# A change to a kernel

A Trainium2 kernel in Tile. Each change is traced through the code before it is run; then its result is given, and at the end why.

## The inputs

From the reference program:

~~~python
D_MODEL = 2048
BATCH = 1
SEQ = 256
DEPTH = 1
MEM_LEN = 256
MIX_W = D_MODEL
LRU_W = MIX_W // 4
LRU_BLOCKS = 4
LRU_CONV = 4
LRU_C = 8.0
ML_W = 3 * MIX_W // 8
ML_HEADS = 4
ML_DH = ML_W // ML_HEADS
ML_QKV_BLOCK = 4
ML_CONV = 4
ML_CHUNK = 128
MO_W = MIX_W - LRU_W - ML_W
MO_HEADS = 6
MO_DH = MO_W // MO_HEADS
MOBA_BLOCK = 256
MOBA_TOPK = 3
MOBA_Q_CHUNK = 16
XA_HEADS = 4
XA_DH = 128
XA_W = XA_HEADS * XA_DH
RMS_EPS = 1e-6
LN_EPS = 1e-5
NEG_INF = -1e30
SPLIT_SIZES = (LRU_W, LRU_W, ML_W, ML_W, ML_W, ML_HEADS, ML_HEADS, MO_W, MO_W, MO_W, MO_W)
IN_COLS = sum(SPLIT_SIZES)
SPLIT_POINTS = tuple(int(v) for v in np.cumsum(SPLIT_SIZES)[:-1])
kernel_name = "hybrid_lru_mlstm_moba_block"
~~~

The reference program's inputs, by name, type and shape:

~~~text
x: float32 [1, 256, 2048]
mem: float32 [1, 256, 2048]
mix_norm_g: float32 [1, 2048]
w_in: float32 [1, 2048, 6408]
lru_conv_w: float32 [1, 4, 512]
lru_conv_b: float32 [1, 512]
lru_wa: float32 [1, 4, 128, 128]
lru_ba: float32 [1, 512]
lru_wx: float32 [1, 4, 128, 128]
lru_bx: float32 [1, 512]
lru_lambda: float32 [1, 512]
ml_conv_w: float32 [1, 4, 768]
ml_conv_b: float32 [1, 768]
ml_wq: float32 [1, 192, 4, 4]
ml_wk: float32 [1, 192, 4, 4]
ml_wv: float32 [1, 192, 4, 4]
ml_bi: float32 [1, 4]
ml_bf: float32 [1, 4]
ml_norm_g: float32 [1, 768]
w_out: float32 [1, 2048, 2048]
xa_norm_g: float32 [1, 2048]
mem_norm_g: float32 [1, 2048]
xa_wq: float32 [1, 2048, 512]
xa_wkv: float32 [1, 2048, 1024]
xa_wo: float32 [1, 512, 2048]
final_norm_g: float32 [2048]
~~~

## The kernel

This version passes the check below.

~~~python
from collections import deque
from contextlib import ExitStack
import concourse.bass as bass
import concourse.tile as tile
from concourse import mybir
from concourse._compat import with_exitstack
from concourse.masks import make_identity
F32 = mybir.dt.float32
F32R = mybir.dt.float32r
AF = mybir.ActivationFunctionType
OP = mybir.AluOpType
AX = mybir.AxisListType
PSUM = bass.MemoryType.PSUM
T = 256
D = 2048
NK = D // 128
ML_DH = 192
RMS_EPS = 1e-6
LN_EPS = 1e-5
SLOPES = [0.25, 0.0625, 0.015625, 0.00390625, 0.5, 0.125]
DH_SCALE = 128 ** -0.5
ML_SCALE = ML_DH ** -0.5
O_LX, O_LZ, O_U, O_O, O_Z, O_IF, O_Q, O_K, O_V, O_MZ = (
    0, 512, 1024, 1792, 2560, 3328, 3336, 4104, 4872, 5640)
def _cols(*starts):
    return [(s, 128) for s in starts]
def _t(off, *tiles):
    return [off + 128 * i for i in tiles]
GROUPS = [
    ("lx", "w_in", "W", "x", _cols(*_t(O_LX, 0, 1, 2, 3))),
    ("u0", "w_in", "W", "x", _cols(*_t(O_U, 0, 1, 2, 3))),
    ("u1", "w_in", "W", "x", _cols(*_t(O_U, 4, 5), *_t(O_LZ, 0, 1))),
    ("o0", "w_in", "X", "x", [(O_O, 384), (O_IF, 8)]),
    ("o1", "w_in", "X", "x", [(O_O + 384, 384)]),
    ("q0", "w_in", "W", "x", _cols(*_t(O_LZ, 2, 3), *_t(O_Q, 0, 1))),
    ("q1", "w_in", "W", "x", _cols(*_t(O_Q, 2, 3, 4, 5))),
    ("k0", "w_in", "W", "x", _cols(*_t(O_K, 0, 1, 2, 3))),
    ("k1", "w_in", "W", "x", _cols(*_t(O_K, 4, 5), *_t(O_Z, 0, 1))),
    ("v0", "w_in", "X", "x", [(O_V, 384)]),
    ("v1", "w_in", "X", "x", [(O_V + 384, 384)]),
    ("z0", "w_in", "W", "x", _cols(*_t(O_Z, 2, 3, 4, 5))),
    ("z1", "w_in", "W", "x", _cols(*_t(O_MZ, 0, 1, 2, 3))),
    ("z2", "w_in", "W", "x", _cols(*_t(O_MZ, 4, 5))),
    ("out0", "w_out", "X", "y", [(0, 512)]),
    ("out1", "w_out", "X", "y", [(512, 512)]),
    ("out2", "w_out", "X", "y", [(1024, 512)]),
    ("out3", "w_out", "X", "y", [(1536, 512)]),
    ("ck", "xa_wkv", "W", "m", _cols(0, 128, 256, 384)),
    ("cq", "xa_wq", "X", "h", [(0, 512)]),
    ("cv", "xa_wkv", "X", "m", [(512, 512)]),
    ("wo0", "xa_wo", "X", "c", [(0, 512)]),
    ("wo1", "xa_wo", "X", "c", [(512, 512)]),
    ("wo2", "xa_wo", "X", "c", [(1024, 512)]),
    ("wo3", "xa_wo", "X", "c", [(1536, 512)]),
]
VEC = [("mix_g", 16), ("xa_g", 16), ("mem_g", 16), ("cw", 16), ("cb", 4), ("ba", 4), ("bx", 4),
       ("lam", 4), ("mcw", 24), ("mcb", 6), ("ng", 6), ("wq", 24), ("wk", 24), ("wv", 24), ("bif", 8)]
VO = {}
_n = 0
for _name, _w in VEC:
    VO[_name] = _n
    _n += _w
NV = _n
def _chunks():
    out, off = [], 0
    for g, (name, mat, kind, act, cols) in enumerate(GROUPS):
        n = sum(c for _, c in cols)
        nk = 4 if mat == "xa_wo" else NK
        for j in range(nk // 2):
            out.append((g, j, n, off))
            off += 2 * 128 * n
    return out, off
CHUNKS, WS_SIZE = _chunks()
@with_exitstack
def kernel_body(ctx: ExitStack, tc: tile.TileContext, xT, memT, x, mem, ws, vec_d, lw_d, fg_d, out):
    nc = tc.nc
    V, S, P, G = nc.vector, nc.scalar, nc.tensor, nc.gpsimd
    cst = ctx.enter_context(tc.tile_pool(name="cst", bufs=1))
    acts = ctx.enter_context(tc.tile_pool(name="acts", bufs=16))
    wraw = ctx.enter_context(tc.tile_pool(name="wraw", bufs=4))
    whl = ctx.enter_context(tc.tile_pool(name="whl", bufs=6))
    stage = ctx.enter_context(tc.tile_pool(name="stage", bufs=2))
    wk = ctx.enter_context(tc.tile_pool(name="wk", bufs=1))
    bdp = ctx.enter_context(tc.tile_pool(name="bdp", bufs=2))
    sm = ctx.enter_context(tc.tile_pool(name="sm", bufs=1))
    accp = ctx.enter_context(tc.tile_pool(name="accp", bufs=2, space=PSUM))
    psp = ctx.enter_context(tc.tile_pool(name="psp", bufs=4, space=PSUM))
    ctx.enter_context(tc.manual_schedule())
    RAW_BUFS, SPLIT_AHEAD = 4, 4
    nps = [0]
    def ps():
        nps[0] += 1
        return psp.tile([128, 512], F32, tag="ps", name=f"ps{nps[0]}")
    def big(tag, *shape):
        n = 1
        for s in shape:
            n *= s
        t = wk.tile([128, 1556], F32, tag=f"w{tag}", name=f"w{tag}")
        v = t[:, :n]
        if len(shape) == 2:
            v = v.rearrange("p (a b) -> p a b", a=shape[0])
        elif len(shape) == 3:
            v = v.rearrange("p (a b c) -> p a b c", a=shape[0], b=shape[1])
        return v
    def small(name, *shape):
        t = sm.tile([128, *shape], F32, name=name, tag=name)
        return t
    def tt(out, a, b, op):
        V.tensor_tensor(out, a, b, op)
    def stt(out, a, s, b, op0, op1):
        V.scalar_tensor_tensor(out, a, s, b, op0=op0, op1=op1)
    raw, hi_w, lo_w = {}, {}, {}
    vec = cst.tile([128, NV], F32, name="vec")
    def vc(name, i, n=1):
        return vec[:, VO[name] + i:VO[name] + i + n]
    def load(i):
        if i >= len(CHUNKS):
            return
        g, j, n, off = CHUNKS[i]
        r = wraw.tile([128, 1024], F32, tag="raw", name=f"raw{i}")
        raw[i] = r
        nc.sync.dma_start(r[:, :2 * n], bass.AP(tensor=ws.tensor, offset=ws.offset + off,
                                                ap=[[2 * n, 128], [1, 2 * n]]))
    def split(i):
        if i >= len(CHUNKS):
            return
        g, j, n, off = CHUNKS[i]
        r = raw.pop(i)
        h = whl.tile([128, 1024], F32R, tag="wh", name=f"wh{i}")
        l = whl.tile([128, 1024], F32R, tag="wl", name=f"wl{i}")
        if GROUPS[g][0] == "cq":
            for kk in range(2):
                sl = slice(kk * n, (kk + 1) * n)
                gk = vc("xa_g", 2 * j + kk)
                S.activation(h[:, sl], r[:, sl], AF.Copy, scale=gk)
                stt(l[:, sl], r[:, sl], gk, h[:, sl].bitcast(F32), OP.mult, OP.subtract)
        else:
            S.activation(h[:, :2 * n], r[:, :2 * n], AF.Copy)
            tt(l[:, :2 * n], r[:, :2 * n], h[:, :2 * n].bitcast(F32), OP.subtract)
        hi_w[i], lo_w[i] = h, l
    act_hi = {"x": [None] * 8, "y": [None] * 8, "m": [None] * 8, "h": [None] * 8, "c": [None] * 2}
    act_lo = {"x": [None] * 8, "y": [None] * 8, "m": [None] * 8, "h": [None] * 8, "c": [None] * 2}
    def act_pair(which, j):
        h = acts.tile([128, 512], F32R, tag="ah", name=f"ah_{which}{j}")
        l = acts.tile([128, 512], F32R, tag="al", name=f"al_{which}{j}")
        act_hi[which][j], act_lo[which][j] = h, l
        return h, l
    staged = {}
    def stage_load(which, src, j):
        if which == "x":
            if j % 3 == 0:
                staged["big"] = big(5 + j // 3, 3, 2, 256)
            t = staged["big"][:, j % 3]
        else:
            t = stage.tile([128, 2, 256], F32, tag="st", name=f"st_{which}{j}")
        staged[which, j] = t
        nc.sync.dma_start(t, src[:, 2 * j:2 * j + 2, :])
    def stage_split(which, gname, j):
        t = staged.pop((which, j))
        h, l = act_pair(which, j)
        for kk in range(2):
            sl = slice(kk * 256, kk * 256 + 256)
            gk = vc(gname, 2 * j + kk)
            S.activation(h[:, sl], t[:, kk, :], AF.Copy, scale=gk)
            stt(l[:, sl], t[:, kk, :], gk, h[:, sl].bitcast(F32), OP.mult, OP.subtract)
    def split_pair(which, j, src):
        h, l = act_pair(which, j)
        S.activation(h, src, AF.Copy)
        tt(l, src, h.bitcast(F32), OP.subtract)
    acc = {}
    def mm(i):
        g, j, n, off = CHUNKS[i]
        name, mat, kind, act, cols = GROUPS[g]
        h, l = hi_w.pop(i), lo_w.pop(i)
        if j == 0:
            acc[g] = accp.tile([128, 2, 512], F32, tag="acc", name=f"acc_{name}")
        a = acc[g]
        xh, xl = act_hi[act][j], act_lo[act][j]
        for kk in range(2):
            first = j == 0 and kk == 0
            last = j == 7 and kk == 1
            if kind == "W":
                mv_h, mv_l = xh[:, kk * 256:kk * 256 + 256], xl[:, kk * 256:kk * 256 + 256]
                for m in range(n // 128):
                    o = a[:, m // 2, (m % 2) * 256:(m % 2) * 256 + 256]
                    sl = slice(kk * n + m * 128, kk * n + m * 128 + 128)
                    P.matmul(o, h[:, sl], mv_h, start=first and m % 2 == 0, stop=False, skip_group_check=True)
                    P.matmul(o, h[:, sl], mv_l, start=False, stop=False, skip_group_check=True)
                    P.matmul(o, l[:, sl], mv_h, start=False, stop=last, skip_group_check=True)
            else:
                mh, ml = h[:, kk * n:kk * n + n], l[:, kk * n:kk * n + n]
                for t in range(2):
                    o = a[:, t, :n]
                    sl = slice(kk * 256 + t * 128, kk * 256 + t * 128 + 128)
                    P.matmul(o, xh[:, sl], mh, start=first, stop=False)
                    P.matmul(o, xh[:, sl], ml, start=False, stop=False)
                    P.matmul(o, xl[:, sl], mh, start=False, stop=last)
    for j in range(2):
        stage_load("x", xT, j)
        if j == 0:
            nc.sync.dma_start(vec, vec_d)
        load(j)
    stage_load("x", xT, 2)
    load(2)
    ident = cst.tile([128, 128], F32, name="ident")
    make_identity(nc, ident)
    ones = cst.tile([128, 256], F32, name="ones")
    V.memset(ones, 1.0)
    lw = big(9, 8, 128)
    def iota_dist(tile_ap, base):
        n = tile_ap.shape[-1]
        G.iota(tile_ap, pattern=[[-1, n]], base=base, channel_multiplier=1, allow_small_or_imprecise_dtypes=True)
        G.affine_select(tile_ap, tile_ap, pattern=[[-1, n]], compare_op=OP.is_ge, fill=1e32, base=base,
                        channel_multiplier=1)
    cmask = small("mask", 384)
    dmask = cst.tile([128, 32, 4], F32, name="dmask")
    bd = {}
    def expand(name):
        t = bdp.tile([128, 6, 128], F32, name=f"bd_{name}", tag="bd")
        bd[name] = t
        for c in range(6):
            G.tensor_tensor(t[:, c, :].rearrange("p (b o) -> p b o", o=4), dmask,
                            vc(name, 4 * c, 4)[:, None, :].to_broadcast([128, 32, 4]), OP.mult)
    def late_consts():
        G.memset(cmask, 0.0)
        for sl, n in ((slice(0, 256), 256), (slice(256, 384), 128)):
            G.affine_select(cmask[:, sl], cmask[:, sl], pattern=[[1, n]], compare_op=OP.is_ge, fill=-1e30, base=0,
                            channel_multiplier=-1)
        G.memset(dmask, 1.0)
        G.affine_select(dmask, dmask, pattern=[[-4, 32], [0, 4]], compare_op=OP.is_ge, fill=0.0, base=0,
                        channel_multiplier=1)
        G.affine_select(dmask, dmask, pattern=[[4, 32], [0, 4]], compare_op=OP.is_ge, fill=0.0, base=3,
                        channel_multiplier=-1)
        expand("wq")
        expand("wk")
    half = small("half", 8)
    V.memset(half, -0.5)
    def rstd_of(out_t, ssq, n, eps):
        V.tensor_scalar(out_t, ssq, 1.0 / n, eps, op0=OP.mult, op1=OP.add)
        w = out_t.shape[-1]
        G.tensor_tensor(out_t, out_t, half[:, :w], OP.pow)
    def log1p(out_t, e, name):
        n = e.shape[-1]
        s, q, s2 = small(name + "_s", n), small(name + "_q", n), small(name + "_s2", n)
        V.tensor_scalar(q, e, 2.0, None, op0=OP.add)
        V.reciprocal(q, q)
        tt(s, e, q, OP.mult)
        tt(s2, s, s, OP.mult)
        V.tensor_scalar(q, s2, 1.0 / 15.0, None, op0=OP.mult)
        for c in (13, 11, 9, 7, 5, 3):
            stt(q, q, 1.0 / c, s2, OP.add, OP.mult)
        stt(q, q, 1.0, s, OP.add, OP.mult)
        V.tensor_scalar(out_t, q, 2.0, None, op0=OP.mult)
    sp8, nsp8 = small("sp8", 4), small("nsp8", 4)
    def softplus_lam():
        lam = vc("lam", 0, 4)
        e, m = small("sp_e", 4), small("sp_m", 4)
        stt(e, lam, -1.0, lam, OP.mult, OP.max)
        S.activation(e, e, AF.Exp, scale=-1.0)
        log1p(sp8, e, "sp")
        V.tensor_scalar(m, lam, -1.0, 0.0, op0=OP.mult, op1=OP.max)
        tt(sp8, sp8, m, OP.add)
        V.tensor_scalar(sp8, sp8, 8.0, None, op0=OP.mult)
        V.tensor_scalar(nsp8, sp8, -1.0, None, op0=OP.mult)
    rstd = {}
    rrow = {}
    def stats(which, src, tags):
        ssq = small(f"ssq_{which}", 2, 2)
        tiles = []
        for t in range(2):
            for hf in range(2):
                p = big(tags[2 * t + hf], 1024)
                nc.sync.dma_start(p, src[t * 128:t * 128 + 128, hf * 1024:hf * 1024 + 1024])
                tiles.append((t, hf, p))
        if which == "m":
            yield
        for t, hf, p in tiles:
            S.activation(p, p, AF.Square, accum_out=ssq[:, t, hf:hf + 1])
            yield
        r = small(f"rstd_{which}", 2)
        rstd[which] = r
        tt(r, ssq[:, :, 0], ssq[:, :, 1], OP.add)
        rstd_of(r, r, D, RMS_EPS)
        yield
        d = small("yt", 512)[:, :256].rearrange("p (a b) -> p a b", a=2)
        for t in range(2):
            V.tensor_scalar(d[:, t, :], ident, r[:, t:t + 1], None, op0=OP.mult)
        yield
        p = ps()
        P.matmul(p[:, :256], ones[:, :128], d.rearrange("p a b -> p (a b)"), start=True, stop=True)
        rr = small("rrow", 256)
        rrow[which] = rr
        S.activation(rr, p[:, :256], AF.Copy)
    def rb(which):
        return rrow[which][:, None, :].to_broadcast([128, 2, 256])
    def bank(a, b):
        return a[:, b, :].rearrange("p (a b) -> p a b", a=2)
    L = {}
    def lru_evac(a):
        xp = big(1, 4, 259)
        L["xp"] = xp
        V.memset(xp[:, :, 0:3], 0.0)
        for b in range(2):
            tt(xp[:, 2 * b:2 * b + 2, 3:259], bank(a, b), rb("x"), OP.mult)
        yield
    def lru_core():
        xp = L["xp"]
        xc = big(2, 4, 256)
        for c in range(4):
            S.activation(xc[:, c, :], xp[:, c, 0:256], AF.Identity, scale=vc("cw", 4 * c), bias=vc("cb", c))
            for j in range(1, 4):
                stt(xc[:, c, :], xp[:, c, j:j + 256], vc("cw", 4 * c + j), xc[:, c, :], OP.mult, OP.add)
            yield
        r, ig = big(3, 4, 256), big(4, 4, 256)
        for c in range(4):
            p = ps()
            P.matmul(p[:, :256], lw[:, c, :], xc[:, c, :], start=True, stop=True)
            P.matmul(p[:, 256:], lw[:, 4 + c, :], xc[:, c, :], start=True, stop=True)
            S.activation(r[:, c, :], p[:, :256], AF.Sigmoid, bias=vc("ba", c))
            S.activation(ig[:, c, :], p[:, 256:], AF.Sigmoid, bias=vc("bx", c))
            yield
        aa, th = big(5, 4, 256), big(6, 4, 256)
        for c in range(4):
            S.activation(aa[:, c, :], r[:, c, :], AF.Exp, scale=nsp8[:, c:c + 1])
            S.activation(th[:, c, :], r[:, c, :], AF.Tanh, scale=sp8[:, c:c + 1])
            if c % 2:
                yield
        tt(r, aa, aa, OP.mult)
        yield
        stt(th, r, 1.0, th, OP.add, OP.mult)
        yield
        S.activation(th, th, AF.Sqrt)
        tt(ig, ig, xc, OP.mult)
        yield
        tt(ig, th, ig, OP.mult)
        yield
        for c in range(4):
            V.tensor_tensor_scan(r[:, c, :], aa[:, c, :], ig[:, c, :], 0.0, op0=OP.mult, op1=OP.add)
        L["h"] = r
        yield
    def silu_evac(dst, a, b):
        tt(dst, bank(a, b), rb("x"), OP.mult)
        S.activation(dst, dst, AF.Silu)
    def lru_z(a, b, c):
        if c == 0:
            L["sz"] = big(1, 4, 256)
        silu_evac(L["sz"][:, c:c + 2, :], a, b)
        yield
    def lru_y():
        for j in range(2):
            yt = small("yt", 512)
            tt(yt, L["h"][:, 2 * j:2 * j + 2, :].rearrange("p a b -> p (a b)"),
               L["sz"][:, 2 * j:2 * j + 2, :].rearrange("p a b -> p (a b)"), OP.mult)
            split_pair("y", j, yt)
            yield
    M = {}
    def u_evac(a, b, c):
        if c == 0:
            M["u"] = big(7, 6, 259)
            V.memset(M["u"][:, :, 0:3], 0.0)
        tt(M["u"][:, c:c + 2, 3:259], bank(a, b), rb("x"), OP.mult)
        yield
    def ml_conv():
        u, uc = M["u"], big(8, 6, 256)
        M["uc"] = uc
        for c in range(6):
            S.activation(uc[:, c, :], u[:, c, 0:256], AF.Identity, scale=vc("mcw", 4 * c), bias=vc("mcb", c))
            for j in range(1, 4):
                stt(uc[:, c, :], u[:, c, j:j + 256], vc("mcw", 4 * c + j), uc[:, c, :], OP.mult, OP.add)
            yield
        for c in range(0, 6, 2):
            S.activation(uc[:, c:c + 2, :], uc[:, c:c + 2, :], AF.Silu)
        yield
    def o_evac(a, part):
        if part == 0:
            M["o"] = big(9, 2, 768)
            M["if"] = small("if", 2, 8)
            for t in range(2):
                stt(M["if"][:, t, :], a[:, t, 384:392], rstd["x"][:, t:t + 1], vc("bif", 0, 8), OP.mult, OP.add)
        for t in range(2):
            S.activation(M["o"][:, t, part * 384:part * 384 + 384], a[:, t, :384], AF.Sigmoid,
                         scale=rstd["x"][:, t:t + 1])
        yield
    def ml_gates():
        iff = M["if"]
        lf, e = small("lf", 8), small("lf_e", 8)
        f = iff[:, :, 4:8]
        e3 = e.rearrange("p (a b) -> p a b", a=2)
        lf3 = lf.rearrange("p (a b) -> p a b", a=2)
        stt(e3, f, -1.0, f, OP.mult, OP.max)
        S.activation(e, e, AF.Exp, scale=-1.0)
        log1p(lf, e, "lf")
        stt(lf3, f, 0.0, lf3, OP.min, OP.subtract)
        w = big(6, 6, 256)[:4]
        sel = w[:, 4:6, :].rearrange("p a (b c) -> p (a b) c", b=2)
        M["sel"] = sel
        G.memset(sel, 1.0)
        for h in range(4):
            G.affine_select(sel[:, h, :], sel[:, h, :], pattern=[[0, 128]], compare_op=OP.is_equal, fill=0.0,
                            base=-h, channel_multiplier=1)
        yield
        p = ps()
        for t in range(2):
            P.transpose(p[:4, t * 128:t * 128 + 128], lf3[:, t, :], ident)
            P.transpose(p[:4, 256 + t * 128:256 + t * 128 + 128], iff[:, t, 0:4], ident)
        cb, av, cm, ncm = (w[:, i, :] for i in range(4))
        V.tensor_tensor_scan(cb, ones[:4, :], p[:4, 0:256], 0.0, op0=OP.mult, op1=OP.add)
        tt(av, p[:4, 256:512], cb, OP.subtract)
        V.tensor_tensor_scan(cm, ones[:4, :], av, 0.0, op0=OP.mult, op1=OP.max)
        V.tensor_scalar(ncm, cm, -1.0, None, op0=OP.mult)
        tt(cb, ncm, cb, OP.subtract)
        M["ncm"] = ncm
        yield
        p = ps()
        for t in range(2):
            P.transpose(p[:, t * 8:t * 8 + 4], av[:, t * 128:t * 128 + 128], ident[:4, :4])
            P.transpose(p[:, t * 8 + 4:t * 8 + 8], cb[:, t * 128:t * 128 + 128], ident[:4, :4])
        p3 = p[:, :16].rearrange("p (a b) -> p a b", a=2)
        acol, enb = small("acol", 2, 4), small("enb", 2, 4)
        V.tensor_copy(acol, p3[:, :, 0:4])
        S.activation(enb, p3[:, :, 4:8], AF.Exp)
        M["acol"], M["enb"] = acol, enb
        yield
    def ml_qkv():
        u, uc = M["u"], M["uc"]
        qT, kT, v = big(2, 6, 256), big(5, 6, 256), big(4, 2, 4, 193)
        M["q"], M["k"], M["v"] = qT, kT, v
        V.memset(v[:, :, :, 192:193], 1.0)
        for dst, w, sc in ((qT, "wq", 1.0), (kT, "wk", ML_SCALE)):
            for c in range(0, 6, 2):
                p = ps()
                for cc in range(2):
                    P.matmul(p[:, cc * 256:cc * 256 + 256], bd[w][:, c + cc, :], uc[:, c + cc, :], start=True, stop=True)
                S.activation(dst[:, c:c + 2, :], p.rearrange("p (a b) -> p a b", a=2), AF.Copy, scale=sc)
                yield
            if w == "wq":
                expand("wv")
        for t in range(2):
            for hp in range(2):
                p = ps()
                for c in range(3):
                    P.matmul(p[:, c * 128:c * 128 + 128], u[:, 3 * hp + c, 3 + t * 128:3 + t * 128 + 128],
                             bd["wv"][:, 3 * hp + c, :], start=True, stop=True)
                S.activation(v[:, t, 2 * hp:2 * hp + 2, 0:192], p[:, :384].rearrange("p (a b) -> p a b", a=2), AF.Copy)
            yield
    FULL = [0, 2, 3, 5]
    HALF = [(1, 0), (1, 64), (4, 0), (4, 64)]
    def ml_heads():
        qT, kT, v = M["q"], M["k"], M["v"]
        acol, ncm = M["acol"], M["ncm"]
        hh = big(3, 2, 768)
        M["h"] = hh
        E, Sp, PT, ND = {}, {}, {}, {}
        def scores(h):
            pn = ps()
            P.matmul(pn[:, :256], M["sel"][:, h, :], ncm, start=True, stop=True)
            e = small(f"mo_l{h % 2}", 384)
            E[h] = e
            stt(e[:, :256], pn[:, :256], acol[:, 0, h:h + 1], cmask[:, :256], OP.add, OP.add)
            stt(e[:, 256:], pn[:, 128:256], acol[:, 1, h:h + 1], cmask[:, 256:], OP.add, OP.add)
            S.activation(e, e, AF.Exp)
            p = ps()
            f, (hf, b) = FULL[h], HALF[h]
            for sl, s0, j0 in ((slice(0, 256), 0, 0), (slice(256, 384), 128, 128)):
                P.matmul(p[:, sl], kT[:, f, s0:s0 + 128], qT[:, f, j0:256], start=True, stop=False)
                P.matmul(p[:, sl], kT[b:b + 64, hf, s0:s0 + 128], qT[b:b + 64, hf, j0:256], start=False, stop=True)
            tt(e, p[:, :384], e, OP.mult)
        def values(h):
            e = E[h]
            for t in range(2):
                if h % 2 == 0:
                    ND[t] = ps()
                o = ND[t][:, (h % 2) * 193:(h % 2) * 193 + 193]
                P.matmul(o, e[:, t * 128:t * 128 + 128], v[:, 0, h, :], start=True, stop=t == 0)
                if t:
                    P.matmul(o, e[:, 256:384], v[:, 1, h, :], start=False, stop=True)
        def outputs(hp):
            for t in range(2):
                nd = ND[t][:, :386].rearrange("p (a b) -> p a b", a=2)
                rd = small("ml_rd", 2)
                tt(rd, nd[:, :, 192], M["enb"][:, t, 2 * hp:2 * hp + 2], OP.max)
                stt(rd, nd[:, :, 192], -1.0, rd, OP.mult, OP.max)
                V.reciprocal(rd, rd)
                for hh_ in range(2):
                    h = 2 * hp + hh_
                    sl = slice(h * 192, h * 192 + 192)
                    stt(hh[:, t, sl], nd[:, hh_, 0:192], rd[:, hh_:hh_ + 1], M["o"][:, t, sl], OP.mult, OP.mult)
        for n in range(6):
            if n < 4:
                scores(n)
            yield
            if 1 <= n <= 4:
                values(n - 1)
            yield
            if n in (2, 4):
                outputs(n // 2 - 1)
            yield
    def ml_norm():
        hh = M["h"]
        mv, rs = small("ml_mv", 8, 2), small("ml_rs", 8)
        for t in range(2):
            for h in range(4):
                st = small("ml_st", 6)
                V.bn_stats(st, hh[:, t, h * 192:h * 192 + 192])
                V.bn_aggr(mv[:, 4 * t + h, :], st)
            yield
        V.tensor_scalar(rs, mv[:, :, 1], LN_EPS, None, op0=OP.add)
        G.tensor_tensor(rs, rs, half[:, :8], OP.pow)
        yield
        for t in range(2):
            for h in range(4):
                sl = slice(h * 192, h * 192 + 192)
                i = 4 * t + h
                V.tensor_scalar(hh[:, t, sl], hh[:, t, sl], mv[:, i, 0:1], rs[:, i:i + 1], op0=OP.subtract, op1=OP.mult)
            yield
        hT = big(5, 6, 256)
        M["hT"] = hT
        for c in range(0, 6, 2):
            p = ps()
            for cc in range(2):
                for t in range(2):
                    P.transpose(p[:, cc * 256 + t * 128:cc * 256 + t * 128 + 128],
                                hh[:, t, (c + cc) * 128:(c + cc) * 128 + 128], ident)
            for cc in range(2):
                S.activation(hT[:, c + cc, :], p[:, cc * 256:cc * 256 + 256], AF.Copy, scale=vc("ng", c + cc))
            yield
    def ml_z(a, b, c):
        if c == 0:
            M["sz"] = big(6, 6, 256)
        silu_evac(M["sz"][:, c:c + 2, :], a, b)
        yield
    def gated_y(src, sz, base):
        for j in range(3):
            yt = small("yt", 512)
            tt(yt, src[:, 2 * j:2 * j + 2, :].rearrange("p a b -> p (a b)"),
               sz[:, 2 * j:2 * j + 2, :].rearrange("p a b -> p (a b)"), OP.mult)
            split_pair("y", base + j, yt)
            yield
    B = {}
    def qk_evac(which, tag, a, b, c):
        if c == 0:
            B[which] = big(tag, 6, 256)
        tt(B[which][:, c:c + 2, :], bank(a, b), rb("x"), OP.mult)
        yield
    def v_evac(a, part):
        if part == 0:
            B["v"] = big(9, 2, 768)
        for t in range(2):
            S.activation(B["v"][:, t, part * 384:part * 384 + 384], a[:, t, :384], AF.Copy, scale=rstd["x"][:, t:t + 1])
        yield
    def mo_heads():
        q, k, v = B["q"], B["k"], B["v"]
        dist = small("mask", 384)
        iota_dist(dist[:, :128], 0)
        iota_dist(dist[:, 128:], 128)
        oT = big(1, 6, 256)
        B["o"] = oT
        Lg, PT = {}, {}
        def scores(h):
            p = ps()
            P.matmul(p[:, 0:128], q[:, h, 0:128], k[:, h, 0:128], start=True, stop=True)
            P.matmul(p[:, 128:384], q[:, h, 128:256], k[:, h, :], start=True, stop=True)
            l = small(f"mo_l{h % 2}", 384)
            Lg[h] = l
            stt(l, dist, -SLOPES[h] / DH_SCALE, p[:, :384], OP.mult, OP.add)
            mx, sm_ = small(f"mo_mx{h % 3}", 2), small(f"mo_sm{h % 3}", 2)
            V.reduce_max(mx[:, 0:1], l[:, 0:128], axis=AX.X)
            V.reduce_max(mx[:, 1:2], l[:, 128:384], axis=AX.X)
            V.tensor_scalar(mx, mx, -DH_SCALE, None, op0=OP.mult)
            for t, sl in ((0, slice(0, 128)), (1, slice(128, 384))):
                S.activation(l[:, sl], l[:, sl], AF.Exp, scale=DH_SCALE, bias=mx[:, t:t + 1], accum_out=sm_[:, t:t + 1])
            V.reciprocal(sm_, sm_)
            for t, sl in ((0, slice(0, 128)), (1, slice(128, 384))):
                V.tensor_scalar(l[:, sl], l[:, sl], sm_[:, t:t + 1], None, op0=OP.mult)
        def transposes(h):
            l = Lg[h]
            p = ps()
            for i in range(3):
                P.transpose(p[:, i * 128:i * 128 + 128], l[:, i * 128:i * 128 + 128], ident)
            pt = small(f"mo_p{h % 2}", 384)
            PT[h] = pt
            S.activation(pt, p[:, :384], AF.Copy)
        def values(h):
            pt = PT[h]
            p = ps()
            vs = slice(h * 128, h * 128 + 128)
            P.matmul(p[:, 0:256], v[:, 0, vs], pt[:, 0:256], start=True, stop=False, skip_group_check=True)
            P.matmul(p[:, 128:256], v[:, 1, vs], pt[:, 256:384], start=False, stop=True, skip_group_check=True)
            V.tensor_copy(oT[:, h, :], p[:, 0:256])
        for n in range(8):
            if n < 6:
                scores(n)
            if n >= 2:
                values(n - 2)
            if 1 <= n <= 6:
                transposes(n - 1)
            yield
    def mo_z(a, b, c):
        if c == 0:
            B["sz"] = big(2, 6, 256)
        silu_evac(B["sz"][:, c:c + 2, :], a, b)
        yield
    def mo_y(j0, j1):
        for j in range(j0, j1):
            yt = small("yt", 512)
            tt(yt, B["o"][:, 2 * j:2 * j + 2, :].rearrange("p a b -> p (a b)"),
               B["sz"][:, 2 * j:2 * j + 2, :].rearrange("p a b -> p (a b)"), OP.mult)
            split_pair("y", 5 + j, yt)
            yield
    X1 = {}
    XT_TAGS = (3, 4, 7, 8)
    ssq1 = small("ssq1", 2, 4)
    def x1_load(g):
        X1[g] = big(XT_TAGS[g], 2, 512)
        nc.sync.dma_start(X1[g], bass.AP(tensor=x.tensor, offset=x.offset + g * 512,
                                         ap=[[D, 128], [128 * D, 2], [1, 512]]))
        return
        yield
    def x1_evac(a, g):
        t1 = X1[g]
        for t in range(2):
            tt(t1[:, t, :], a[:, t, :], t1[:, t, :], OP.add)
            junk = small("yt", 512)
            S.activation(junk, t1[:, t, :], AF.Square, accum_out=ssq1[:, t, g:g + 1])
        yield
        for j in range(2):
            p = ps()
            for kk in range(2):
                for t in range(2):
                    P.transpose(p[:, kk * 256 + t * 128:kk * 256 + t * 128 + 128],
                                t1[:, t, (2 * j + kk) * 128:(2 * j + kk) * 128 + 128], ident)
            split_pair("h", 2 * g + j, p)
            yield
    def x1_rstd():
        r = small("rstd_1", 2)
        rstd["1"] = r
        V.reduce_sum(r, ssq1, axis=AX.X)
        rstd_of(r, r, D, RMS_EPS)
        yield
    def mem_prep():
        for j in range(8):
            stage_load("m", memT, j)
            yield
            if j >= 1:
                stage_split("m", "mem_g", j - 1)
                yield
        stage_split("m", "mem_g", 7)
        yield
    C = {}
    def ck_evac(a):
        C["k"] = big(1, 4, 256)
        for b in range(2):
            tt(C["k"][:, 2 * b:2 * b + 2, :], bank(a, b), rb("m"), OP.mult)
        yield
    def cq_evac(a):
        q = big(2, 2, 512)
        for t in range(2):
            S.activation(q[:, t, :], a[:, t, :], AF.Copy, scale=rstd["1"][:, t:t + 1])
        yield
        qT = big(5, 2, 512)
        for t in range(2):
            p = ps()
            for h in range(4):
                P.transpose(p[:, h * 128:h * 128 + 128], q[:, t, h * 128:h * 128 + 128], ident)
            S.activation(qT[:, t, :], p, AF.Copy)
        yield
        pr = [big(6, 4, 256), big(9, 4, 256)]
        for t in range(2):
            mx, sm_ = small(f"ca_mx{t}", 4), small(f"ca_sm{t}", 4)
            for hp in range(2):
                p = ps()
                for hh_ in range(2):
                    h = 2 * hp + hh_
                    P.matmul(p[:, hh_ * 256:hh_ * 256 + 256], qT[:, t, h * 128:h * 128 + 128], C["k"][:, h, :],
                             start=True, stop=True)
                V.reduce_max(mx[:, 2 * hp:2 * hp + 2], p.rearrange("p (a b) -> p a b", a=2), axis=AX.X)
                V.tensor_scalar(mx[:, 2 * hp:2 * hp + 2], mx[:, 2 * hp:2 * hp + 2], -DH_SCALE, None, op0=OP.mult)
                for hh_ in range(2):
                    h = 2 * hp + hh_
                    S.activation(pr[t][:, h, :], p[:, hh_ * 256:hh_ * 256 + 256], AF.Exp, scale=DH_SCALE,
                                 bias=mx[:, h:h + 1], accum_out=sm_[:, h:h + 1])
            V.reciprocal(sm_, sm_)
            for h in range(4):
                V.tensor_scalar(pr[t][:, h, :], pr[t][:, h, :], sm_[:, h:h + 1], None, op0=OP.mult)
            yield
        C["pT"] = [big(2, 4, 2, 128), big(5, 4, 2, 128)]
        for t in range(2):
            for hp in range(2):
                p = ps()
                for i in range(4):
                    h, m = 2 * hp + i // 2, i % 2
                    P.transpose(p[:, i * 128:i * 128 + 128], pr[t][:, h, m * 128:m * 128 + 128], ident)
                S.activation(C["pT"][t][:, 2 * hp:2 * hp + 2, :, :].rearrange("p a b c -> p (a b c)"), p, AF.Copy)
            yield
    def cv_out(a):
        v = big(6, 2, 512)
        for t in range(2):
            S.activation(v[:, t, :], a[:, t, :], AF.Copy, scale=rstd["m"][:, t:t + 1])
        C["oh"], C["ol"] = [], []
        for t in range(2):
            p = ps()
            for h in range(4):
                for m in range(2):
                    P.matmul(p[:, h * 128:h * 128 + 128], v[:, m, h * 128:h * 128 + 128], C["pT"][t][:, h, m, :],
                             start=m == 0, stop=m == 1)
            oh, ol = act_pair("c", t)
            S.activation(oh, p, AF.Copy)
            tt(ol, p, oh.bitcast(F32), OP.subtract)
            C["oh"].append(oh)
            C["ol"].append(ol)
    ssq2 = small("ssq2", 2, 4)
    fgt = []
    def fg_load(tags):
        for i, tag in enumerate(tags):
            t = big(tag, 1024)
            fgt.append(t)
            nc.sync.dma_start(t, bass.AP(tensor=fg_d.tensor, offset=fg_d.offset + i * 1024, ap=[[0, 128], [1, 1024]]))
    def wo_unit(first, g, t):
        p = ps()
        for h in range(4):
            i = first + 2 * g + h // 2
            hw, lw_ = hi_w[i], lo_w[i]
            sl, n = slice(h * 128, h * 128 + 128), (h % 2) * 512
            P.matmul(p, C["oh"][t][:, sl], hw[:, n:n + 512], start=h == 0, stop=False)
            P.matmul(p, C["oh"][t][:, sl], lw_[:, n:n + 512], start=False, stop=False)
            P.matmul(p, C["ol"][t][:, sl], hw[:, n:n + 512], start=False, stop=h == 3)
        x1 = X1[g][:, t, :]
        tt(x1, p, x1, OP.add)
        junk = small("yt", 512)
        S.activation(junk, x1, AF.Square, accum_out=ssq2[:, t, g:g + 1])
    def final(t):
        r = small(f"rstd_2{t}", 1)
        V.reduce_sum(r, ssq2[:, t, :], axis=AX.X)
        rstd_of(r, r, D, RMS_EPS)
        for g in range(4):
            x1 = X1[g][:, t, :]
            gb = fgt[g // 2][:, (g % 2) * 512:(g % 2) * 512 + 512]
            if g % 2 == 0:
                S.activation(x1, x1, AF.Copy, scale=r)
                G.tensor_tensor(x1, x1, gb, OP.mult)
            else:
                stt(x1, x1, r, gb, OP.mult, OP.mult)
            nc.sync.dma_start(out[t * 128:t * 128 + 128, g * 512:g * 512 + 512], x1)
    queue = deque()
    def bg(*gens):
        queue.extend(gens)
    def urgent(*gens):
        for g in reversed(gens):
            queue.appendleft(g)
    def step():
        while queue:
            try:
                next(queue[0])
                return
            except StopIteration:
                queue.popleft()
    def drain():
        while queue:
            step()
    def call(f, *args):
        f(*args)
        yield
    def done(name, a):
        if name == "lx":
            urgent(lru_evac(a))
            bg(call(softplus_lam), lru_core())
        elif name == "u0":
            urgent(u_evac(a, 0, 0), u_evac(a, 1, 2))
        elif name == "u1":
            urgent(u_evac(a, 0, 4), lru_z(a, 1, 0))
            bg(ml_conv(), ml_qkv())
        elif name == "o0":
            urgent(o_evac(a, 0))
            bg(ml_gates())
        elif name == "o1":
            urgent(o_evac(a, 1))
        elif name == "q0":
            urgent(lru_z(a, 0, 2), qk_evac("q", 7, a, 1, 0))
            bg(lru_y(), ml_heads())
        elif name == "q1":
            urgent(qk_evac("q", 7, a, 0, 2), qk_evac("q", 7, a, 1, 4))
        elif name == "k0":
            urgent(qk_evac("k", 8, a, 0, 0), qk_evac("k", 8, a, 1, 2))
            bg(ml_norm())
        elif name == "k1":
            urgent(qk_evac("k", 8, a, 0, 4), ml_z(a, 1, 0))
        elif name == "v0":
            urgent(v_evac(a, 0))
        elif name == "v1":
            urgent(v_evac(a, 1))
            bg(mo_heads())
        elif name == "z0":
            urgent(ml_z(a, 0, 2), ml_z(a, 1, 4))
            bg(gated_y(M["hT"], M["sz"], 2))
        elif name == "z1":
            urgent(mo_z(a, 0, 0), mo_z(a, 1, 2))
            bg(mo_y(0, 2))
        elif name == "z2":
            urgent(mo_z(a, 0, 4))
            bg(mo_y(2, 3), x1_load(0), x1_load(1), stats("m", mem, (5, 6, 9, 1)), x1_load(2), x1_load(3), mem_prep())
        elif name.startswith("out"):
            g = int(name[3])
            urgent(x1_evac(a, g))
            if g == 3:
                bg(x1_rstd())
        elif name == "ck":
            urgent(ck_evac(a))
        elif name == "cq":
            urgent(cq_evac(a))
        elif name == "cv":
            C["acc"] = a
    first_wo = next(i for i, c in enumerate(CHUNKS) if GROUPS[c[0]][0] == "wo0")
    NS = first_wo
    bg(stats("x", x, (1, 2, 3, 4)))
    for j in range(2):
        stage_split("x", "mix_g", j)
        split(j)
    for j in range(3, 8):
        stage_load("x", xT, j)
        if j < 6:
            load(j)
    nc.sync.dma_start(lw, lw_d)
    late_consts()
    nl, nsx = 6, 2
    nsp = 2
    for i in range(NS):
        while nsx < 8 and nsx <= i + 2:
            stage_split("x", "mix_g", nsx)
            nsx += 1
        while nsp <= min(i + SPLIT_AHEAD, 2 * i + 2):
            split(nsp)
            nsp += 1
            while nl < nsp + RAW_BUFS:
                load(nl)
                nl += 1
        mm(i)
        g, j = CHUNKS[i][:2]
        if (j == 7):
            done(GROUPS[g][0], acc.pop(g))
        step()
        if i < 8:
            step()
    drain()
    cv_out(C["acc"])
    fg_load((1, 9))
    while nsp < first_wo + 6:
        split(nsp)
        nsp += 1
        load(nl)
        nl += 1
    wo_unit(first_wo, 0, 0)
    wo_unit(first_wo, 0, 1)
    while nsp < len(CHUNKS):
        split(nsp)
        nsp += 1
    for g in range(1, 4):
        wo_unit(first_wo, g, 0)
    final(0)
    for g in range(1, 4):
        wo_unit(first_wo, g, 1)
    final(1)
def kernel(**inputs):
    import numpy as np
    import concourse.bacc as bacc
    from concourse.bass_utils import run_bass_kernel_spmd
    a = {k: np.asarray(v) for k, v in inputs.items()}
    x, mem = a["x"][0], a["mem"][0]
    def tok_t(m):
        return np.ascontiguousarray(m.T.reshape(NK, 128, T).transpose(1, 0, 2))
    mats = {k: a[k][0] for k in ("w_in", "w_out", "xa_wq", "xa_wkv", "xa_wo")}
    parts = []
    for name, mat, kind, act, cols in GROUPS:
        w = np.concatenate([mats[mat][:, s:s + c] for s, c in cols], axis=1)
        n = w.shape[1]
        w = w.reshape(-1, 2, 128, n).transpose(0, 2, 1, 3)
        parts.append(w.reshape(-1))
    ws = np.concatenate(parts)
    def col(v):
        return v.reshape(-1, 128).T
    def taps(w):
        return w.T.reshape(-1, 128, 4).transpose(1, 0, 2).reshape(128, -1)
    def blocks(w):
        return w.reshape(6, 128, 4).transpose(1, 0, 2).reshape(128, 24)
    vec = np.concatenate([
        col(a["mix_norm_g"][0]), col(a["xa_norm_g"][0]), col(a["mem_norm_g"][0]),
        taps(a["lru_conv_w"][0]), col(a["lru_conv_b"][0]), col(a["lru_ba"][0]), col(a["lru_bx"][0]),
        col(a["lru_lambda"][0]), taps(a["ml_conv_w"][0]), col(a["ml_conv_b"][0]), col(a["ml_norm_g"][0]),
        blocks(a["ml_wq"][0]), blocks(a["ml_wk"][0]), blocks(a["ml_wv"][0]),
        np.tile(np.concatenate([a["ml_bi"][0], a["ml_bf"][0]])[None, :], (128, 1))], axis=1)
    lw = np.concatenate([a["lru_wa"][0], a["lru_wx"][0]], axis=0).transpose(1, 0, 2)
    arrays = {"xT": tok_t(x), "memT": tok_t(mem), "x": x, "mem": mem, "ws": ws, "vec": vec, "lw": lw,
              "fg": a["final_norm_g"]}
    arrays = {k: np.ascontiguousarray(v) for k, v in arrays.items()}
    nc = bacc.Bacc("TRN2", target_bir_lowering=False, num_devices=1)
    aps = [nc.dram_tensor(k, v.shape, F32, kind="ExternalInput").ap() for k, v in arrays.items()]
    out = nc.dram_tensor("out", (T, D), F32, kind="ExternalOutput").ap()
    with tile.TileContext(nc) as tc:
        kernel_body(tc, *aps, out)
    r = run_bass_kernel_spmd(nc, [arrays], core_ids=[0])
    return r.results[0]["out"].reshape(1, T, D)
~~~

## The check

Each version is built for the chip and then run in the instruction-level simulator with its race detector on. The run must end, and the outputs must be finite and agree with the reference within bounds. A version can fail by a data race, a semaphore race, a deadlock, NaN or inf, wrong values, a read of memory that it has not written, or a refusal by the build. The simulator fills memory that was never written with NaN and refuses most reads of bytes that still belong to an earlier tile. Tile gives a tile its slot at its first write; tiles of one tag take their slots in the order in which the code first writes them, while other ready work may be reordered; a deadlock over slots is found when the kernel is built. The race detector takes semaphore waits and drains, with what follows from them, as order. Queue order serves between TensorE's matmuls and transposes, except in the row-tile case below; on another engine it does not order a compute instruction's write after an earlier compute instruction's read, whatever the distance. It also counts as data races, when nothing orders them, two engines on one PSUM bank and 32-partition quadrant, reads included; two matmuls from different row tiles of one tiling mode into one bank and quadrant; and two Pool instructions in which different Q7 cores both read or both write the same 16 partitions, the cores being counted from each operand's start partition. A wait on an engine's compute instruction covers its earlier compute instructions. Most reads of SBUF or PSUM bytes last written under another tensor's name are refused, padding included.

## Change 1, to the kernel above

~~~diff
--- before.py
+++ after.py
@@ -76,7 +76,7 @@
     nc = tc.nc
     V, S, P, G = nc.vector, nc.scalar, nc.tensor, nc.gpsimd
     cst = ctx.enter_context(tc.tile_pool(name="cst", bufs=1))
-    acts = ctx.enter_context(tc.tile_pool(name="acts", bufs=16))
+    acts = ctx.enter_context(tc.tile_pool(name="acts", bufs=8))
     wraw = ctx.enter_context(tc.tile_pool(name="wraw", bufs=4))
     whl = ctx.enter_context(tc.tile_pool(name="whl", bufs=6))
     stage = ctx.enter_context(tc.tile_pool(name="stage", bufs=2))
@@ -119,6 +119,11 @@
         g, j, n, off = CHUNKS[i]
         r = wraw.tile([128, 1024], F32, tag="raw", name=f"raw{i}")
         raw[i] = r
+        if i < 2:
+            for kk in range(2):
+                nc.sync.dma_start(r[:, kk * n:kk * n + n], bass.AP(tensor=ws.tensor, offset=ws.offset + off + kk * n,
+                                                                  ap=[[2 * n, 128], [1, n]]))
+            return
         nc.sync.dma_start(r[:, :2 * n], bass.AP(tensor=ws.tensor, offset=ws.offset + off,
                                                 ap=[[2 * n, 128], [1, 2 * n]]))
     def split(i):
@@ -128,7 +133,12 @@
         r = raw.pop(i)
         h = whl.tile([128, 1024], F32R, tag="wh", name=f"wh{i}")
         l = whl.tile([128, 1024], F32R, tag="wl", name=f"wl{i}")
-        if GROUPS[g][0] == "cq":
+        if i < 2:
+            for kk in range(2):
+                sl = slice(kk * n, (kk + 1) * n)
+                S.activation(h[:, sl], r[:, sl], AF.Copy)
+                tt(l[:, sl], r[:, sl], h[:, sl].bitcast(F32), OP.subtract)
+        elif GROUPS[g][0] == "cq":
             for kk in range(2):
                 sl = slice(kk * n, (kk + 1) * n)
                 gk = vc("xa_g", 2 * j + kk)
@@ -141,8 +151,9 @@
     act_hi = {"x": [None] * 8, "y": [None] * 8, "m": [None] * 8, "h": [None] * 8, "c": [None] * 2}
     act_lo = {"x": [None] * 8, "y": [None] * 8, "m": [None] * 8, "h": [None] * 8, "c": [None] * 2}
     def act_pair(which, j):
-        h = acts.tile([128, 512], F32R, tag="ah", name=f"ah_{which}{j}")
-        l = acts.tile([128, 512], F32R, tag="al", name=f"al_{which}{j}")
+        tag = "y" if which in "ym" else "x"
+        h = acts.tile([128, 512], F32R, tag="h" + tag, name=f"ah_{which}{j}")
+        l = acts.tile([128, 512], F32R, tag="l" + tag, name=f"al_{which}{j}")
         act_hi[which][j], act_lo[which][j] = h, l
         return h, l
     staged = {}
@@ -163,6 +174,7 @@
             gk = vc(gname, 2 * j + kk)
             S.activation(h[:, sl], t[:, kk, :], AF.Copy, scale=gk)
             stt(l[:, sl], t[:, kk, :], gk, h[:, sl].bitcast(F32), OP.mult, OP.subtract)
+        return t
     def split_pair(which, j, src):
         h, l = act_pair(which, j)
         S.activation(h, src, AF.Copy)
@@ -195,13 +207,10 @@
                     P.matmul(o, xh[:, sl], mh, start=first, stop=False)
                     P.matmul(o, xh[:, sl], ml, start=False, stop=False)
                     P.matmul(o, xl[:, sl], mh, start=False, stop=last)
-    for j in range(2):
+    nc.scalar.dma_start(vec, vec_d)
+    for j in range(3):
         stage_load("x", xT, j)
-        if j == 0:
-            nc.sync.dma_start(vec, vec_d)
         load(j)
-    stage_load("x", xT, 2)
-    load(2)
     ident = cst.tile([128, 128], F32, name="ident")
     make_identity(nc, ident)
     ones = cst.tile([128, 256], F32, name="ones")
@@ -212,7 +221,6 @@
         G.iota(tile_ap, pattern=[[-1, n]], base=base, channel_multiplier=1, allow_small_or_imprecise_dtypes=True)
         G.affine_select(tile_ap, tile_ap, pattern=[[-1, n]], compare_op=OP.is_ge, fill=1e32, base=base,
                         channel_multiplier=1)
-    cmask = small("mask", 384)
     dmask = cst.tile([128, 32, 4], F32, name="dmask")
     bd = {}
     def expand(name):
@@ -222,10 +230,6 @@
             G.tensor_tensor(t[:, c, :].rearrange("p (b o) -> p b o", o=4), dmask,
                             vc(name, 4 * c, 4)[:, None, :].to_broadcast([128, 32, 4]), OP.mult)
     def late_consts():
-        G.memset(cmask, 0.0)
-        for sl, n in ((slice(0, 256), 256), (slice(256, 384), 128)):
-            G.affine_select(cmask[:, sl], cmask[:, sl], pattern=[[1, n]], compare_op=OP.is_ge, fill=-1e30, base=0,
-                            channel_multiplier=-1)
         G.memset(dmask, 1.0)
         G.affine_select(dmask, dmask, pattern=[[-4, 32], [0, 4]], compare_op=OP.is_ge, fill=0.0, base=0,
                         channel_multiplier=1)
@@ -264,24 +268,24 @@
         V.tensor_scalar(nsp8, sp8, -1.0, None, op0=OP.mult)
     rstd = {}
     rrow = {}
-    def stats(which, src, tags):
-        ssq = small(f"ssq_{which}", 2, 2)
-        tiles = []
-        for t in range(2):
-            for hf in range(2):
-                p = big(tags[2 * t + hf], 1024)
-                nc.sync.dma_start(p, src[t * 128:t * 128 + 128, hf * 1024:hf * 1024 + 1024])
-                tiles.append((t, hf, p))
-        if which == "m":
-            yield
-        for t, hf, p in tiles:
-            S.activation(p, p, AF.Square, accum_out=ssq[:, t, hf:hf + 1])
-            yield
+    sq = {}
+    def square(which, t, j):
+        if j == 0:
+            sq[which] = small("mask", 512)
+            S.activation(sq[which], t.rearrange("p a b -> p (a b)"), AF.Square)
+        else:
+            q = small("yt", 512)
+            S.activation(q, t.rearrange("p a b -> p (a b)"), AF.Square)
+            G.tensor_tensor(sq[which], sq[which], q, OP.add)
+    def stats(which):
+        p = ps()
+        for t in range(2):
+            for kk in range(2):
+                P.matmul(p[:, t:t + 1], sq[which][:, kk * 256 + t * 128:kk * 256 + t * 128 + 128], ones[:, 0:1],
+                         start=kk == 0, stop=kk == 1)
         r = small(f"rstd_{which}", 2)
         rstd[which] = r
-        tt(r, ssq[:, :, 0], ssq[:, :, 1], OP.add)
-        rstd_of(r, r, D, RMS_EPS)
-        yield
+        rstd_of(r, p[:, 0:2], D, RMS_EPS)
         d = small("yt", 512)[:, :256].rearrange("p (a b) -> p a b", a=2)
         for t in range(2):
             V.tensor_scalar(d[:, t, :], ident, r[:, t:t + 1], None, op0=OP.mult)
@@ -371,6 +375,7 @@
         for c in range(0, 6, 2):
             S.activation(uc[:, c:c + 2, :], uc[:, c:c + 2, :], AF.Silu)
         yield
+        yield
     def o_evac(a, part):
         if part == 0:
             M["o"] = big(9, 2, 768)
@@ -391,6 +396,12 @@
         S.activation(e, e, AF.Exp, scale=-1.0)
         log1p(lf, e, "lf")
         stt(lf3, f, 0.0, lf3, OP.min, OP.subtract)
+        cmask = small("mask", 512)[:, :384]
+        M["mask"] = cmask
+        G.memset(cmask, 0.0)
+        for sl, n in ((slice(0, 256), 256), (slice(256, 384), 128)):
+            G.affine_select(cmask[:, sl], cmask[:, sl], pattern=[[1, n]], compare_op=OP.is_ge, fill=-1e30, base=0,
+                            channel_multiplier=-1)
         w = big(6, 6, 256)[:4]
         sel = w[:, 4:6, :].rearrange("p a (b c) -> p (a b) c", b=2)
         M["sel"] = sel
@@ -447,7 +458,7 @@
     HALF = [(1, 0), (1, 64), (4, 0), (4, 64)]
     def ml_heads():
         qT, kT, v = M["q"], M["k"], M["v"]
-        acol, ncm = M["acol"], M["ncm"]
+        acol, ncm, cmask = M["acol"], M["ncm"], M["mask"]
         hh = big(3, 2, 768)
         M["h"] = hh
         E, Sp, PT, ND = {}, {}, {}, {}
@@ -550,7 +561,7 @@
         yield
     def mo_heads():
         q, k, v = B["q"], B["k"], B["v"]
-        dist = small("mask", 384)
+        dist = small("mask", 512)[:, :384]
         iota_dist(dist[:, :128], 0)
         iota_dist(dist[:, 128:], 128)
         oT = big(1, 6, 256)
@@ -588,12 +599,12 @@
             P.matmul(p[:, 128:256], v[:, 1, vs], pt[:, 256:384], start=False, stop=True, skip_group_check=True)
             V.tensor_copy(oT[:, h, :], p[:, 0:256])
         for n in range(8):
-            if n < 6:
-                scores(n)
             if n >= 2:
                 values(n - 2)
             if 1 <= n <= 6:
                 transposes(n - 1)
+            if n < 6:
+                scores(n)
             yield
     def mo_z(a, b, c):
         if c == 0:
@@ -636,15 +647,6 @@
         rstd["1"] = r
         V.reduce_sum(r, ssq1, axis=AX.X)
         rstd_of(r, r, D, RMS_EPS)
-        yield
-    def mem_prep():
-        for j in range(8):
-            stage_load("m", memT, j)
-            yield
-            if j >= 1:
-                stage_split("m", "mem_g", j - 1)
-                yield
-        stage_split("m", "mem_g", 7)
         yield
     C = {}
     def ck_evac(a):
@@ -726,21 +728,20 @@
             P.matmul(p, C["ol"][t][:, sl], hw[:, n:n + 512], start=False, stop=h == 3)
         x1 = X1[g][:, t, :]
         tt(x1, p, x1, OP.add)
-        junk = small("yt", 512)
-        S.activation(junk, x1, AF.Square, accum_out=ssq2[:, t, g:g + 1])
+        S.activation(p, x1, AF.Square, accum_out=ssq2[:, t, g:g + 1])
+        tt(x1, x1, fgt[g // 2][:, (g % 2) * 512:(g % 2) * 512 + 512], OP.mult)
     def final(t):
         r = small(f"rstd_2{t}", 1)
         V.reduce_sum(r, ssq2[:, t, :], axis=AX.X)
         rstd_of(r, r, D, RMS_EPS)
         for g in range(4):
             x1 = X1[g][:, t, :]
-            gb = fgt[g // 2][:, (g % 2) * 512:(g % 2) * 512 + 512]
-            if g % 2 == 0:
+            if g % 2:
                 S.activation(x1, x1, AF.Copy, scale=r)
-                G.tensor_tensor(x1, x1, gb, OP.mult)
+                nc.scalar.dma_start(out[t * 128:t * 128 + 128, g * 512:g * 512 + 512], x1)
             else:
-                stt(x1, x1, r, gb, OP.mult, OP.mult)
-            nc.sync.dma_start(out[t * 128:t * 128 + 128, g * 512:g * 512 + 512], x1)
+                V.tensor_scalar(x1, x1, r, None, op0=OP.mult)
+                nc.sync.dma_start(out[t * 128:t * 128 + 128, g * 512:g * 512 + 512], x1)
     queue = deque()
     def bg(*gens):
         queue.extend(gens)
@@ -797,12 +798,12 @@
             bg(mo_y(0, 2))
         elif name == "z2":
             urgent(mo_z(a, 0, 4))
-            bg(mo_y(2, 3), x1_load(0), x1_load(1), stats("m", mem, (5, 6, 9, 1)), x1_load(2), x1_load(3), mem_prep())
+            bg(mo_y(2, 3), x1_load(0), x1_load(1), x1_load(2), x1_load(3))
         elif name.startswith("out"):
             g = int(name[3])
             urgent(x1_evac(a, g))
             if g == 3:
-                bg(x1_rstd())
+                bg(x1_rstd(), stats("m"))
         elif name == "ck":
             urgent(ck_evac(a))
         elif name == "cq":
@@ -811,35 +812,46 @@
             C["acc"] = a
     first_wo = next(i for i, c in enumerate(CHUNKS) if GROUPS[c[0]][0] == "wo0")
     NS = first_wo
-    bg(stats("x", x, (1, 2, 3, 4)))
+    xt = {}
     for j in range(2):
-        stage_split("x", "mix_g", j)
+        xt[j] = stage_split("x", "mix_g", j)
         split(j)
     for j in range(3, 8):
         stage_load("x", xT, j)
         if j < 6:
             load(j)
-    nc.sync.dma_start(lw, lw_d)
-    late_consts()
-    nl, nsx = 6, 2
-    nsp = 2
+    nl, nsx, nsp, nsq = 6, 2, 2, 0
     for i in range(NS):
         while nsx < 8 and nsx <= i + 2:
-            stage_split("x", "mix_g", nsx)
+            xt[nsx] = stage_split("x", "mix_g", nsx)
             nsx += 1
-        while nsp <= min(i + SPLIT_AHEAD, 2 * i + 2):
+        while nsp <= min(i + SPLIT_AHEAD, max(i + 2, 2 * i - 2)):
             split(nsp)
             nsp += 1
             while nl < nsp + RAW_BUFS:
                 load(nl)
                 nl += 1
         mm(i)
+        if i == 0:
+            late_consts()
+        if i == 3:
+            nc.sync.dma_start(lw, lw_d)
+        while nsq < nsx and nsq < 2 * i - 2:
+            square("x", xt[nsq], nsq)
+            nsq += 1
+            if nsq == 8:
+                bg(stats("x"))
         g, j = CHUNKS[i][:2]
-        if (j == 7):
+        if GROUPS[g][0] == "out3":
+            if j == 0:
+                stage_load("m", memT, 0)
+                stage_load("m", memT, 1)
+            square("m", stage_split("m", "mem_g", j), j)
+            if j < 6:
+                stage_load("m", memT, j + 2)
+        if j == 7:
             done(GROUPS[g][0], acc.pop(g))
         step()
-        if i < 8:
-            step()
     drain()
     cv_out(C["acc"])
     fg_load((1, 9))
~~~

### Trace

1. Hunks in order.
- `acts` bufs 16 to 8; tags split into hx/lx (x, h, c) and hy/ly (y, m).
- `load` and `split` for chunks 0 and 1 work per `kk` half.
- `stage_split` returns `t`.
- `vec` is loaded on the scalar queue.
- `cmask` moves into `ml_gates`; tag "mask" becomes 512 wide.
- New `square`; `stats` becomes matmuls into `p[:, t:t+1]`.
- Extra `yield` in `ml_conv`.
- `mo_heads` loop order changes.
- `mem_prep` is removed; m is staged, split and squared inside group out3.
- `wo_unit` squares into PSUM `p` and multiplies by `fgt`; `final` is reshaped.
- Main loop: new split bound, `late_consts` and `lw` load move, one `step()` per trip.

2. Acts slots, x side. x0..7 fill the 8 hx slots. h0 is first written in `x1_evac(a, 0)` after out0; the last x reader is group z2, traced earlier. h fills all 8 slots and its last reader is cq, which precedes `cv_out`, where c0 and c1 are written. Both hand-overs have a free slot.

3. Acts slots, y side. y0..7 are read by out0..out3. At out3 trip j, `mm(i)` reads y_j for the last time, then `stage_split("m", "mem_g", j)` takes one hy slot. y0..y_j are finished by then, so a slot is free whichever release comes first. The `stage` pool has 2 slots: st0 and st1 load at j=0, st(j+2) follows the split and square of st_j. This closes.

4. Chunks 0 and 1: n=512, source row stride 1024, offset `off + kk * n`, 512 elements. The halves cover `r[:, 0:1024]` exactly. Raw tiles: preload 0..5, splits 0,1 before the loop; at i=0 the bound is min(4, 2)=2, split(2), then load(6) as 6 < 3+4. Raw 3..6 are live, 4 slots.

5. Squares of x. Condition `nsq < nsx and nsq < 2*i-2`: i=2 squares 0,1; i=3 squares 2,3; i=4 (nsx=7) squares 4,5; i=5 (nsx=8) squares 6,7 and queues `stats("x")`. The step at i=5 runs to the yield, the step at i=6 writes `rrow["x"]`; `lru_evac` first needs it at i=7. The staged tiles w5, w6, w7 stay unreplaced until `lru_core` and `u_evac`. The stats matmuls: groups in column 0 and column 1 of one bank run one after the other, so the second `start` clears only bits of a finished group. Lhs is [128,128], rhs [128,1], giving per-token sums over partitions; both `kk` halves are summed. `rstd_of` reads PSUM on VectorE only; the GpSimd pow works on `r` in SBUF.

6. Queue timeline, one step per trip, group g ending at i=8g+7. A step executes up to one yield.
- i=7 `lru_evac`; 8 softplus; 9-12 conv; 13,14 gates c0,c1; 15,16 `u_evac`; 17,18 gates; 19,20 exp/tanh; 21,22.
- 23,24 urgent u1; 25,26,27 finish `lru_core`, setting `L["h"]`; 28-30 `ml_conv` c0-2.
- 31 `o_evac(0)` takes w9; `lw` was last read at 18, loaded at i=3. 32-34 conv; 35 silu; 36 the extra yield; 37,38 wq.
- 39 `o_evac(1)`; 40 wq; 41-43 wk; 44,45 v; 46 `ml_gates` part 1.
- 47,48 urgent q0; w7 (`u`) was last read at 45, so B["q"] takes it. 49,50 gates; 51,52 `lru_y`; 53.. `ml_heads`.

7. `ml_heads` has 18 yields: 53,54, urgent at 55,56, then 57-62 (8 done), urgent k0 at 63,64 (w8 `uc` finished at 43), 65-70 (14 done). `outputs(1)` is step 15. At 71,72 urgent k1: `ml_z(a, 1, 0)` writes a new w6. `sel` and `ncm` live in the old w6, last read by `scores(3)` at step 10, which is i=66. Closed. 73-76 finish the heads, 77,78 `ml_norm`, 79 `v_evac(0)` takes w9 after M["o"] was last read at 73. 80-82 norm, 83 sets `M["hT"]`, 84,85; it exists before z0 at i=95.

8. Tag "mask", one slot. `sq["x"]` is last read at i=5; `cmask` is written at 46 and read until 66; `dist` is written at 88; `sq["m"]` is written at out3 j=0 (i=136). `cmask[:, :384]` is fully set by the memset, `dist` by the two iotas. Each writer follows the previous tile's last reader.

9. `mo_heads`: v1 ends at 87; steps 88-94 run n=0..6; 95,96 urgent; 97 n=7; 98-100 `gated_y`. In trip n, `values(n-2)` reads mo_p(n%2) before `transposes(n-1)` writes the other tag, and `scores(n)` reuses mo_l(n%2), read by `transposes(n-2)` one trip earlier. `mo_z` at 103 takes w2, finished with the ml heads. y5,y6 at 105,106; z2 ends at 111; y7 at 112, needed by `mm` at 119.

10. `x1_load` holds `return` before `yield`, so at step 113 all four loads are traced together: w3 (hh, finished at 85), w4, w7, w8 (finished at 93). All are free.

11. m statistics and their reader. out3 ends at 143: step 143 is the first part of `x1_evac(3)`, 144,145 the transposes, 146 `x1_rstd`, 147 `stats("m")` part 1, 148 writes `rrow`. `ck_evac` at 151 reads `rb("m")`, and `rstd["m"]` is read in `cv_out`. `square` at out3 j=7 precedes `done`, so all 8 squares are in `sq["m"]`. Tag "yt": `d` is written at 147 and read at 148 with no other yt between; for x, `d` at 5 and 6 likewise, with no square after nsq=8. m_j are all split before ck starts at 144; h7 at 145 precedes cq at 152.

12. `wo_unit`. `tt(x1, p, x1, add)` reads the bank on VectorE; `S.activation(p, x1, Square)` writes it in fp32, legal for ScalarE. It reads the `x1` just written, so it waits on that VectorE instruction, which also orders the bank access. `tt(x1, x1, fgt, mult)` is a write after the ScalarE read; Tile tracks that hazard. The next `ps()` owner opens with `start=h == 0` and overwrites the whole bank. `fg_load((1, 9))` precedes the first `wo_unit`; C["k"] and `pr[1]` are drained. Gain before rstd commutes, and the sum of squares uses the unscaled `x1`.

13. Space. acts: 4 tags × 8 × 2 KiB = 64 KiB, unchanged. "mask" grows by 512 B; `ssq_x`, `ssq_m` go. The margin is not formed here; growth is small.

14. `vec` arrives by a DMA on the scalar queue, HWDGE-capable; its readers depend on it through tile tracking. `bd` wq, wk are expanded at i=0, wv after wq's last read at 40.

15. Weighing. No slot cycle, stale read or value error appears in the trace. The riskiest new accesses are the m pairs reusing y slots, closed by `mm(i)` standing before `stage_split("m", "mem_g", j)`, and the ScalarE write to `p`, closed by its read of `x1`. Residual risk lies in the 512 B growth and the one-column fp32 matmul being refused. The forecast is a pass.

Verdict before the run: it passes the check (chance of passing: 80 in 100).

### Result

The version passed the check.

## Why change 1 passed

A near version deadlocked:

~~~text
DeadlockException: Deadlock detected!
Tile ah_h3_4209 (needed by I-4211, InstActivation from kernel.py::179) is waiting for a slot of tag 'ah' of pool 'acts' (bufs=16); all of that tag's slots are held by ah_h0_3982, ah_h1_4009, ah_h2_4182, ah_m0_3859, ah_m1_3905, ah_m2_4031, ah_m3_4078, ah_m4_4125, ah_y0_1877, ah_y1_1913, ah_y2_3438, ah_y3_3474, ah_y4_3510, ah_y5_3648, ah_y6_3672, ah_y7_3789.
Tile raw138_4217 (needed by I-4218, InstDMACopy from kernel.py::127) is waiting for a slot of tag 'raw' of pool 'wraw' (bufs=4); all of that tag's slots are held by raw134_4111, raw135_4138, raw136_4162, raw137_4190.
[cut]
~~~

From that version to this one (the hunks that bear on the fault; one other is left out):

~~~diff
--- before.py
+++ after.py
@@ -77,5 +77,5 @@
     V, S, P, G = nc.vector, nc.scalar, nc.tensor, nc.gpsimd
     cst = ctx.enter_context(tc.tile_pool(name="cst", bufs=1))
-    acts = ctx.enter_context(tc.tile_pool(name="acts", bufs=16))
+    acts = ctx.enter_context(tc.tile_pool(name="acts", bufs=8))
     wraw = ctx.enter_context(tc.tile_pool(name="wraw", bufs=4))
     whl = ctx.enter_context(tc.tile_pool(name="whl", bufs=6))
@@ -152,6 +152,7 @@
     act_lo = {"x": [None] * 8, "y": [None] * 8, "m": [None] * 8, "h": [None] * 8, "c": [None] * 2}
     def act_pair(which, j):
-        h = acts.tile([128, 512], F32R, tag="ah", name=f"ah_{which}{j}")
-        l = acts.tile([128, 512], F32R, tag="al", name=f"al_{which}{j}")
+        tag = "y" if which in "ym" else "x"
+        h = acts.tile([128, 512], F32R, tag="h" + tag, name=f"ah_{which}{j}")
+        l = acts.tile([128, 512], F32R, tag="l" + tag, name=f"al_{which}{j}")
         act_hi[which][j], act_lo[which][j] = h, l
         return h, l
@@ -647,13 +648,4 @@
         V.reduce_sum(r, ssq1, axis=AX.X)
         rstd_of(r, r, D, RMS_EPS)
-        yield
-    def mem_prep():
-        for j in range(8):
-            stage_load("m", memT, j)
-            yield
-            if j >= 1:
-                square("m", stage_split("m", "mem_g", j - 1), j - 1)
-                yield
-        square("m", stage_split("m", "mem_g", 7), 7)
         yield
     C = {}
@@ -807,10 +799,10 @@
         elif name == "z2":
             urgent(mo_z(a, 0, 4))
-            bg(mo_y(2, 3), x1_load(0), x1_load(1), x1_load(2), x1_load(3), mem_prep(), stats("m"))
+            bg(mo_y(2, 3), x1_load(0), x1_load(1), x1_load(2), x1_load(3))
         elif name.startswith("out"):
             g = int(name[3])
             urgent(x1_evac(a, g))
             if g == 3:
-                bg(x1_rstd())
+                bg(x1_rstd(), stats("m"))
         elif name == "ck":
             urgent(ck_evac(a))
@@ -851,4 +843,11 @@
                 bg(stats("x"))
         g, j = CHUNKS[i][:2]
+        if GROUPS[g][0] == "out3":
+            if j == 0:
+                stage_load("m", memT, 0)
+                stage_load("m", memT, 1)
+            square("m", stage_split("m", "mem_g", j), j)
+            if j < 6:
+                stage_load("m", memT, j + 2)
         if j == 7:
             done(GROUPS[g][0], acc.pop(g))
~~~

The most fragile place is the `acts` slots during the out groups. All four out groups read y0..y7, so those eight tiles stay live until `mm` of out3.

In the near version `mem_prep()` was queued at z2, and every pair shared tag 'ah' with bufs=16. The message lists the holders: y0..y7, m0..m4 and h0..h2, 8+5+3 = 16, while `ah_h3` waits. The m tiles are released only by cv, which reads them after ck, the h tiles only by cq, and the y tiles only by out3. `ah_h3` is written in `x1_evac` for out1, traced ahead of out3's matmuls. The starved `raw138` likely shows the stall reaching the weight stream: chunk 138 is an out3 chunk (136..143). Tile found this at build time, so no program existed.

Two edits remove the cycle. `tag = "y" if which in "ym" else "x"` with bufs=8 gives h the eight x slots, whose last reader is z2. The block `if GROUPS[g][0] == "out3":` stands after `mm(i)`, so m_j is first written only once y_j's last matmul is traced, and y0..y_j are finished by then.

The rule comes from the check's description, the code and the message: a tile takes its slot at its first write, in code order per tag, and keeps it until its last access.

On a chip. No chip run of this version is shown, and a pass in the simulator leaves that open.

The trace in hindsight. Steps 2 and 3 decided it, and step 15 named that m-after-`mm(i)` order as what closes one of its two riskiest accesses; the near version lacked that order, and its early m tiles held five of the slots when `ah_h3` deadlocked.

Step 9 is right where it says `mo_z` "takes w2, finished with the ml heads". `mo_z` takes `big(2, 6, 256)`, and w2 last held `qT` of the mLSTM, read up to `scores(3)` at i=66; that part stands on recount.

Step 13 left the space margin unformed. The build accepted both the 512 B growth of "mask" and the one-column fp32 matmul in `stats`, which settles both doubts of step 15.

To carry over. When a change moves the first write of a long-lived tile family or merges or splits pool tags, count per tag the tiles live at each first write against `bufs`. Check also that the last reader of the tile giving up its slot is traced before that write.
